# A change to a kernel

A Trainium2 kernel in raw Bass. Each change is traced through the code before it is run; then its result is given, and at the end why.

## The inputs

From the reference program:

~~~python
D_MODEL = 1024
BATCH = 1
SEQ = 1024
DEPTH = 1
EXPAND = 2
D_INNER = EXPAND * D_MODEL
D_CONV = D_INNER // 2
D_RET = D_INNER - D_CONV
RET_HEADS = 4
RET_QK_DIM = 256
RET_V_DIM = D_RET // RET_HEADS
CONV_WIDTH = 31
CHUNK = 128
ROPE_BASE = 10000.0
NORM_EPS = 1e-6
N_IN = 3 * D_CONV + 2 * RET_HEADS * RET_QK_DIM + 2 * D_RET
_first_inputs = first_inputs
_narrow_inputs = first_inputs
CHUNK_2 = 64
D_MIX = D_MODEL
HEAD_DIM = 64
GROUP_W = D_MIX // 4
A_GROUPS = GROUP_W // HEAD_DIM
A_BLOCK = 128
B_HEADS = GROUP_W // HEAD_DIM
B_PREV_CHUNKS = 8
B_BAND = (B_PREV_CHUNKS + 1) * CHUNK_2
REL_CLIP = 128
C_HEADS = GROUP_W // HEAD_DIM
IDX_HEADS = 8
IDX_DIM = 64
TOPK_MAX = 256
Q_BLOCK = 128
T5_BUCKETS = 32
T5_MAX_DIST = 128
N_MEM = 256
M_HEADS = GROUP_W // HEAD_DIM
DEEPNORM_ALPHA = (2 * DEPTH) ** 0.25
DEEPNORM_BETA = (8 * DEPTH) ** -0.25
LN_EPS = 1e-5
D_IN = sum(SPLITS)
_first_inputs_2 = second_inputs
_narrow_inputs_2 = second_inputs
CHUNK_3 = 64
D_FF = 2816
def setup_inputs(seed=0):
    out = dict(first_inputs(seed))
    for name, value in second_inputs(seed + 1).items():
        if name != "x":
            out[name + "_2"] = value
    for name, value in third_inputs(seed + 2).items():
        if name != "x":
            out[name + "_3"] = value
    return out
def setup_inputs(seed=0):
    import zlib
    import numpy as np
    out = dict(_drawn_inputs(seed))
    spreads = {}
    factors = {}
    for name, (base, spread) in spreads.items():
        noise = np.random.default_rng([zlib.crc32(name.encode()), seed]).standard_normal(out[name].shape)
        drawn = base * np.exp(spread * noise) if base else spread * noise
        out[name] = __import__('jax').numpy.asarray(drawn.astype(out[name].dtype))
    for name, factor in factors.items():
        out[name] = (out[name] * factor).astype(out[name].dtype)
    return out
~~~

## The kernel

This version passes the check below. Parts that the changes do not touch are left out, as marked.

~~~python
from contextlib import ExitStack
import numpy as np
import concourse.bass as bass
from concourse import mybir
F32 = mybir.dt.float32
F32R = mybir.dt.float32r
I32 = mybir.dt.int32
ACT = mybir.ActivationFunctionType
ALU = mybir.AluOpType
AXX = mybir.AxisListType.X
P = 128
S = 1024
D = 1024
KT = D // P
TT = S // P
HALF = 512
CONV_W = 31
PAD = CONV_W - 1
HEADS = 4
RET_DK = 256
# ... lines 21 to 26 left out
FT = D_FF // P
# ... lines 28 to 32 left out
COL = {}
# ... lines 34 to 37 left out
N_COLS = _at
# ... lines 39 to 44 left out
        self.eng, self.sem, self.n = eng, sem, 0
# ... lines 46 to 56 left out
def build(nc, a, out):
    top = ExitStack()
    held = []
    def sem(name):
        held.append(nc.alloc_semaphore(name))
        return held[-1]
# ... lines 63 to 66 left out
    def at(kb, name, shape, dt=F32):
        size = 4 * int(np.prod(shape[1:]))
        assert kb * 1024 + size <= 206 * 1024, (name, kb, size)
        return nc.alloc_sbuf_tensor_at(name, shape, dt, offset=17 * 1024 + int(kb * 1024))
    with top:
        cols = at(0, "cols", [P, N_COLS])
# ... lines 73 to 78 left out
        wt = at(5, "wt", [P, 2, KT, P])
        pair = [top.enter_context(nc.psum_tensor(f"pair{i}", [P, 2, HALF], F32)) for i in range(4)]
        def col(name, i=None, n=1):
            at, count = COL[name]
            return cols[:, at:at + count] if i is None else cols[:, at + i:at + i + n]
        def flat(pr):
            return pr[:, :, :].rearrange("p a b -> p (a b)")
        def half_slot(w, s):
            return w[:, s, 0:4, :].rearrange("p a b -> p (a b)")
# ... lines 88 to 94 left out
        uT = (u_hi, u_lo)
        aT = at(52, "aT", [P, KT, S + PAD])
# ... lines 97 to 113 left out
        glu_w = [sem(f"glu_w{s}") for s in range(2)]
        eps_set, u_hi_ok, u_lo_ok = sem("eps_set"), sem("u_hi_ok"), sem("u_lo_ok")
        with nc.Block() as block:
            @block.sync
            def _(sp):
                sp.dma_start(cols[:], a["cols"]).then_inc(consts_in, 16)
                sp.dma_start(ident[:], a["ident"]).then_inc(consts_in, 16)
                sp.dma_start(adab[:], bcast(a["ada_b"], 0, 3 * D)).then_inc(consts_in, 16)
                for k in range(KT):
                    if k >= 3:
                        sp.wait_ge(ada_used, k - 2)
                    sp.dma_start(ada[:, k % 3, :], a["ada_w"][k * P:(k + 1) * P, :]).then_inc(ada_in[k % 3], 16)
                first_tiles(sp, a["w_conv"], 0, glu_w)
            @block.scalar
            def _(act):
                act.dma_start(x_sb[:], a["x"].rearrange("(t p) d -> p t d", p=P)).then_inc(x_in, 16)
                act.wait_ge(consts_in, 48)
                nc.scalar.activation(cact[:], col("c"), ACT.Silu).then_inc(cact_done, 1)
# ... lines 132 to 139 left out
                nc.scalar.activation(rstd[:], ss[:], ACT.Sqrt, bias=eps6[:], scale=1.0 / D).then_inc(std_done, 1)
                act.wait_ge(diag_done, 1)
                for k in range(KT):
# ... lines 143 to 145 left out
                    nc.scalar.activation(u_raw[:, k % 2, :], flat(pair[(3 + k) % 4]), ACT.Identity,
                                         bias=msum[:, k:k + 1], scale=g1[:, k:k + 1]).then_inc(xt_free, 1)
            @block.vector
            def _(dve):
# ... lines 150 to 167 left out
                nc.vector.tensor_tensor(mod[:, D:2 * D], flat(pair[1]), adab[:, D:2 * D], ALU.add)
                chain.then(nc.vector.tensor_tensor(gate_bc[:], flat(pair[2]), adab[:, 2 * D:3 * D], ALU.add))
                for i in range(16):
                    chain.mark(nc.vector.tensor_tensor_reduce(
                        out=mod[:, i * P:(i + 1) * P], in0=mod[:, i * P:(i + 1) * P],
                        in1=ident[:], scale=1.0, scalar=0.0, op0=ALU.mult, op1=ALU.add,
# ... lines 174 to 177 left out
                for k in range(KT):
# ... lines 179 to 181 left out
                    nc.vector.tensor_tensor(u_lo[:, k, :], u_raw[:, k % 2, :], u_hi[:, k, :].bitcast(F32),
                                            ALU.subtract).then_inc(u_lo_ok, 1)
            @block.tensor
            def _(pe):
                for k in range(KT):
                    pe.wait_ge(cb_done, KT)
                    pe.wait_ge(ada_in[k % 3], 16 * (k // 3 + 1))
                    for n in range(6):
                        last = nc.tensor.matmul(pair[n // 2][:, n % 2, :], cb[:, k, :],
                                                ada[:, k % 3, n * HALF:(n + 1) * HALF],
# ... lines 192 to 206 left out
        def load_tiles(sp, src, first, n, ready, used, base):
            with sp.Fori(0, n // 2) as i:
                for s in range(2):
                    sp.wait_ge(used, i * 2 + (base + s + 1))
                    sp.dma_start(wt[:, s, :, :], src[bass.ds(i * 2 + (first + s), 1), :, :].rearrange(
                        "o p (k c) -> p (o k) c", k=KT)).then_inc(ready[s], 16)
        def multiply_tiles(pe, rhs, n, ready, done, free, base, evac_base, pairs=(0, 1)):
            with pe.Fori(0, n // 2) as i:
                for s in range(2):
                    pe.wait_ge(ready[s], i * 16 + (base // 2 + 1) * 16)
                    pe.wait_ge(free, i * 2 + (evac_base + s + 1))
                    for h in range(2):
                        for k in range(KT):
                            last = nc.tensor.matmul(pair[pairs[s]][:, h, :], wt[:, s, k, :],
                                                    rhs[:, k, h * HALF:(h + 1) * HALF],
                                                    start=(k == 0), stop=(k == KT - 1))
                    last.then_inc(done, 1)
        def split_tiles(pool, parts, n, ready, hi_ok, split, used, base):
            w_hi, w_lo = parts
            with pool.Fori(0, n // 2) as i:
                for s in range(2):
                    pool.wait_ge(ready[s], i * 16 + (base // 2 + 1) * 16)
                    pool.wait_ge(used, i * 2 + (base + s + 1))
                    nc.gpsimd.tensor_tensor(w_hi[:, s, :, :], wt[:, s, :, :],
# ... lines 231 to 233 left out
                    nc.gpsimd.tensor_tensor(w_lo[:, s, :, :], wt[:, s, :, :], w_hi[:, s, :, :].bitcast(F32),
                                            ALU.subtract).then_inc(split, 1)
        def products(bank, w, x, k, n_k, first=True, last=True):
            nc.tensor.matmul(bank, w[0], x[0], start=(first and k == 0), stop=False)
            nc.tensor.matmul(bank, w[0], x[1], start=False, stop=False)
            return nc.tensor.matmul(bank, w[1], x[0], start=False, stop=(last and k == n_k - 1))
        def multiply_split(pe, parts, rhs, n, split, done, free, base, evac_base, pairs=(0, 1)):
            with pe.Fori(0, n // len(pairs)) as i:
                for j, pr in enumerate(pairs):
                    pe.wait_ge(split, i * len(pairs) + (base + j + 3))
                    pe.wait_ge(free, i * len(pairs) + (evac_base + j + 1))
                    for h in range(2):
                        for k in range(KT):
                            last = products(pair[pr][:, h, :], [w[:, j % 2, k, :] for w in parts],
                                            [x[:, k, h * HALF:(h + 1) * HALF] for x in rhs], k, KT)
                    last.then_inc(done, 1)
        def load_rows(sp, src, first, n, ready, split):
            for n in range(first, n):
                if n >= 2:
                    sp.wait_ge(split, n + 1)
                sp.dma_start(half_slot(wt, n % 2), src(n)).then_inc(ready[n % 2], 16)
        def split_rows(pool, parts, n, ready, hi_ok, split, used):
            for n in range(n):
                s = n % 2
                pool.wait_ge(ready[s], 16 * (n // 2 + 1))
                pool.wait_ge(used, n + 1)
                nc.gpsimd.tensor_tensor(half_slot(parts[0], s), half_slot(wt, s),
                                        ones_col[:].broadcast_to([P, HALF]), ALU.mult).then_inc(hi_ok, 1)
                pool.wait_ge(hi_ok, n + 1)
                nc.gpsimd.tensor_tensor(half_slot(parts[1], s), half_slot(wt, s), half_slot(parts[0], s).bitcast(F32),
                                        ALU.subtract).then_inc(split, 1)
        def multiply_rows(pe, parts, x, n, split, used, done, free):
            for n in range(n):
                pe.wait_ge(split, n + 3)
                for t in range(TT):
                    if n >= KT and n % KT == 0:
                        pe.wait_ge(free, (n // KT - 1) * TT + t + 1)
                    last = products(pair[t // 2][:, t % 2, :], [u[:, n % KT, t * P:(t + 1) * P] for u in x],
                                    [half_slot(w, n % 2) for w in parts], n % KT, KT)
                    if n % KT == KT - 1:
                        last.then_inc(done, 1)
                if n % KT == KT - 1:
                    pe.wait_ge(done, (n // KT + 1) * TT)
# ... lines 277 to 424 stand in the diff
                    nc.vector.tensor_tensor(rot2[:], x2, sinT[:], ALU.mult).then_inc(rot_step, 1)
                    dve.wait_ge(rot_step, i * 6 + 1)
                    nc.vector.tensor_tensor(x1, x1, cosT[:], ALU.mult).then_inc(rot_step, 1)
                    dve.wait_ge(rot_step, i * 6 + 2)
                    nc.vector.tensor_tensor(x2, x2, cosT[:], ALU.mult).then_inc(rot_step, 1)
                    dve.wait_ge(rot_step, i * 6 + 3)
# ... lines 431 to 451 stand in the diff
        gate_c = at(181, "gate_c", [P, KT, P])
        state = at(185, "state", [P, HEADS, 2, RET_DK])
        scT = at(193, "scT", [P, HEADS, P])
        ret_mask = at(195, "ret_mask", [P, HEADS, P])
        kd = at(197, "kd", [P, HEADS, RET_DK])
        onorm = at(201, "onorm", [P, HEADS, RET_DK])
        dec = at(205, "dec", [P, 2 * HEADS])
        stat6 = at(205.125, "stat6", [P, HEADS, 6])
        mv = at(205.25, "mv", [P, HEADS, 2])
        rs = at(205.375, "rs", [P, 4, HEADS])
        qk_in = [sem(f"qk_in{s}") for s in range(2)]
        ret_in, gate_in, sc_mm, sc_ok = sem("ret_in"), sem("gate_in"), sem("sc_mm"), sem("sc_ok")
        kt_mm, kd_ok, o_mm, st_mm, st_ok = sem("kt_mm"), sem("kd_ok"), sem("o_mm"), sem("st_mm"), sem("st_ok")
        var_ok, rstd_ok, on_ok, ot_mm, ot_ok, gated = (sem("var_ok"), sem("rstd_ok"), sem("on_ok"), sem("ot_mm"),
                                                       sem("ot_ok"), sem("gated"))
        ret_dve = sem("ret_dve")
        pw_w = [sem(f"pw_w{s}") for s in range(2)]
        gamma = [1.0 - 2.0 ** (-5.0 - h) for h in range(HEADS)]
        with nc.Block() as block:
            @block.sync
            def _(sp):
                sp.dma_start(qk_c[:, 0, :, :], qk[:, :, 0:P].rearrange("k p s -> p k s")).then_inc(qk_in[0], 16)
                sp.dma_start(ret_mask[:], a["ret_mask"]).then_inc(ret_in, 16)
                sp.dma_start(dec[:], a["qk_dec"]).then_inc(ret_in, 16)
                for c in range(TT):
                    if c >= 2:
                        sp.wait_ge(o_mm, c - 1)
                    if c:
                        sp.dma_start(qk_c[:, c % 2, :, :], qk[:, :, c * P:(c + 1) * P].rearrange("k p s -> p k s"))\
                            .then_inc(qk_in[c % 2], 16)
                    if c:
                        sp.wait_ge(gated, c)
                    sp.dma_start(gate_c[:], gates[KT:2 * KT, :, c * P:(c + 1) * P].rearrange("k p s -> p k s"))\
                        .then_inc(gate_in, 16)
                    if c == 1:
                        first_tiles(sp, a["conv_pw"], 0, pw_w)
            @block.tensor
            def _(pe):
# ... lines 490 to 497 left out
                for c in range(TT):
# ... lines 499 to 518 left out
                    for h in range(HEADS):
                        vc = v[:, c, h * RET_DK:(h + 1) * RET_DK]
                        o = pair[2][:, h // 2, h % 2 * RET_DK:(h % 2 + 1) * RET_DK]
# ... lines 522 to 527 left out
                    if c < TT - 1:
                        pe.wait_ge(kd_ok, HEADS * (c + 1))
                        for h in range(HEADS):
                            if h or c:
                                pe.wait_ge(st_ok, HEADS * c + h)
                            for d in range(2):
                                last = nc.tensor.matmul(pair[3][:, 1, d * RET_DK:(d + 1) * RET_DK],
                                                        kd[:, h, d * P:(d + 1) * P], v[:, c, h * RET_DK:(h + 1) * RET_DK],
# ... lines 536 to 539 left out
            def _(act):
                act.wait_ge(ret_in, 32)
                def gains(c):
                    act.wait_ge(ot_mm, c + 1)
                    for j in range(KT):
                        nc.scalar.activation(yrT[:, j, c * P:(c + 1) * P], pair[0][:, j // 4, j % 4 * P:(j % 4 + 1) * P],
                                             ACT.Identity, bias=col("ret_gn_b", j), scale=col("ret_gn_g", j))\
                            .then_inc(ot_ok, 1)
                for c in range(TT):
                    if c < TT - 1:
# ... lines 550 to 552 left out
                        for h in range(HEADS):
                            nc.scalar.activation(kd[:, h, :], pair[1][:, h // 2, h % 2 * RET_DK:(h % 2 + 1) * RET_DK],
                                                 ACT.Copy, scale=dec[:, HEADS + h:HEADS + h + 1]).then_inc(kd_ok, 1)
# ... lines 556 to 597 left out
            def _(pool):
                for c in range(TT):
                    pool.wait_ge(ot_ok, KT * (c + 1))
                    pool.wait_ge(gate_in, 16 * (c + 1))
                    y = yrT[:, :, c * P:(c + 1) * P]
                    nc.gpsimd.tensor_tensor(y, y, gate_c[:], ALU.mult).then_inc(gated, 1)
# ... lines 604 to 617 left out
        with nc.Block() as block:
            @block.sync
            def _(sp):
                load_tiles(sp, a["conv_pw"], 2, KT - 2, pw_w, pw_split, 2)
            @block.gpsimd
            def _(pool):
                pool.sem_inc(pw_split, 2)
                split_tiles(pool, pw_parts, KT, pw_w, pw_hi, pw_split, pw_mm, 0)
            @block.tensor
            def _(pe):
                pe.sem_inc(pw_mm, 2)
# ... lines 629 to 649 left out
            def _(act):
# ... lines 651 to 656 left out
                nc.scalar.activation(inv[:], flat(pair[3]), ACT.Sqrt, bias=eps6[:]).then_inc(std_ok, 1)
                for k in range(KT):
                    act.wait_ge(scaled_ok, k + 1)
                    nc.scalar.activation(cT[:, k, :], cT[:, k, :], ACT.Silu, bias=col("conv_ln_b", k),
                                         scale=col("conv_ln_g", k)).then_inc(act_ok, 1)
                    act.wait_ge(act_ok, k + 1)
                    nc.scalar.activation(c_hi[:, k, :], cT[:, k, :], ACT.Copy).then_inc(c_hi_ok, 1)
# ... lines 664 to 669 left out
            def _(dve):
                dve.sem_inc(pw_out, 2)
                dve.wait_ge(mu_mm, 1)
                for k in range(KT):
                    nc.vector.tensor_tensor(cT[:, k, :], cT[:, k, :], flat(pair[2]), ALU.subtract).then_inc(cent_ok, 1)
# ... lines 675 to 677 left out
                for k in range(KT + 1):
# ... lines 679 to 681 left out
                    if k:
                        dve.wait_ge(c_hi_ok, k)
                        nc.vector.tensor_tensor(c_lo[:, k - 1, :], cT[:, k - 1, :], c_hi[:, k - 1, :].bitcast(F32),
                                                ALU.subtract).then_inc(c_lo_ok, 1)
                with dve.Fori(0, KT // 2) as i:
                    for s in range(2):
                        dve.wait_ge(pw_mm, i * 2 + (s + 3))
                        dve.wait_ge(cg_in[s], i * 16 + 16)
                        nc.vector.tensor_tensor(ycT[:, bass.ds(i * 2 + s, 1), :].rearrange("p o s -> p (o s)"),
                                                flat(pair[s]), cgate[:, s, :], ALU.mult).then_inc(pw_out, 1)
                dve.wait_ge(pw_out, 2 + KT)
        def project_out(tag, lhs, w_tile, w_order, w_loads, res_src, xt, tmp, small, g_bc, b_bc, g_src, b_src, dst,
# ... lines 694 to 708 left out
            with nc.Block() as block:
                @block.sync
                def _(sp):
                    for t in range(ring):
                        sp.dma_start(xt[:, t, :], res_src[t * P:(t + 1) * P, :]).then_inc(res_in[t], 16)
                    for i, (to, src, _) in enumerate(w_loads):
                        sp.dma_start(to, src).then_inc(out_w[i], 16)
                    if prefetch:
                        prefetch(sp)
                    for t in range(TT):
                        sp.wait_ge(h_ok, t + 1)
                        sp.dma_start(dst[t * P:(t + 1) * P, :], xt[:, t % ring, :]).then_inc(h_out, 16)
# ... lines 721 to 763 left out
                def evacuate(act, t):
                    act.wait_ge(tr_mm, t + 1)
                    nc.scalar.activation((hT[0] if parts else hT)[:, :, t * P:(t + 1) * P],
                                         flat(pair[2]).rearrange("p (k s) -> p k s", s=P), ACT.Copy).then_inc(tr_ok, 1)
                @block.scalar
                def _(act):
                    for i, (to, src) in enumerate(vecs):
                        act.dma_start(to[:], bcast(src, 0, D)).then_inc(vec_in, 16)
                    for t in range(TT):
                        if first_norm:
# ... lines 774 to 776 left out
                            nc.scalar.activation(sd, sq_, ACT.Sqrt, bias=eps6[:], scale=1.0 / D).then_inc(norm_sd, 1)
# ... lines 778 to 784 left out
                def _(dve):
                    chain = Count(dve, own)
                    dve.wait_ge(vec_in, 16 * len(vecs))
                    def low_part(t):
                        dve.wait_ge(tr_ok, t + 1)
                        nc.vector.tensor_tensor(hT[1][:, :, t * P:(t + 1) * P],
                                                flat(pair[2]).rearrange("p (k s) -> p k s", s=P),
                                                hT[0][:, :, t * P:(t + 1) * P].bitcast(F32),
                                                ALU.subtract).then_inc(lo_ok, 1)
# ... lines 794 to 872 left out
        with nc.Block() as block:
            @block.sync
            def _(sp):
                load_tiles(sp, a["w_ch2"], chan("iq", 2), 2, ix_w, ix_mm, 2)
                sp.wait_ge(ix_mm, 5)
                sp.dma_start(wt[:, 0, :, :], a["w_ch2"][chan("ik"), :, :].rearrange("p (k c) -> p k c", k=KT))\
                    .then_inc(ix_w[0], 16)
                load_tiles(sp, a["w_ch2"], 0, 16, p2_w, p2_mm, 0)
                load_tiles(sp, a["w_ch2"], 20, 4, p2_w, p2_mm, 16)
            @block.gpsimd
            def _(pool):
                pool.dma_start(w_row[:], a["w_row2"][:, :, NR:N_R2]).then_inc(row_in, 16)
                pool.dma_start(b_row[:], a["b_row2"]).then_inc(row_in, 16)
                pool.dma_start(mem_sb[:], a["mem"].rearrange("(m p) d -> p m d", p=P)).then_inc(mem_in, 16)
                pool.dma_start(w_km[:], a["w_km"].rearrange("o p k -> p o k")).then_inc(mem_in, 16)
                pool.dma_start(w_vm[:], a["w_vm"]).then_inc(mem_in, 16)
                pool.wait_ge(row_mm, TT)
                pool.dma_start(w_row[:], a["w_row2"][:, :, 0:NR]).then_inc(row2_in, 16)
                pool.wait_ge(row2_in, 16)
            @block.tensor
            def _(pe):
# ... lines 894 to 908 left out
                pe.sem_inc(ix_mm, 2)
# ... lines 910 to 918 left out
                pe.sem_inc(p2_mm, 2)
# ... lines 920 to 955 left out
            def _(act):
                def row_evacuation(step, n):
                    for t in range(TT):
                        j = step * TT + t
                        act.wait_ge(row_mm, j + 1)
                        nc.scalar.activation(row2[:, t, n * NR:(n + 1) * NR], pair[2 + j % 4 // 2][:, j % 2, 0:NR],
                                             ACT.Copy).then_inc(row_ok, 1)
                act.sem_inc(ix_out, 2)
                act.wait_ge(bq_ok, 1)
                for i in range(5):
                    o = chan("iq", i) if i < 4 else chan("ik")
                    act.wait_ge(ix_mm, i + 3)
                    nc.scalar.activation(chT[:, o, :], flat(pair[i % 2]), ACT.Identity, bias=col("b_in_2", o),
                                         scale=0.125 if i < 4 else 1.0).then_inc(ix_out, 1)
                row_evacuation(0, 1)
                for n, (t, g) in enumerate(logits):
# ... lines 972 to 975 left out
                    nc.scalar.activation(relu[:, n % 2, 0:w], flat(pair[n % 4])[:, 0:w], ACT.Relu).then_inc(relu_ok, 1)
                row_evacuation(1, 0)
                for m in range(2):
                    act.wait_ge(memT_mm, m + 1)
                    nc.scalar.activation(memT[:, :, m * P:(m + 1) * P],
                                         flat(pair[m]).rearrange("p (k s) -> p k s", s=P), ACT.Copy).then_inc(memT_ok, 1)
                for i in range(4):
                    act.wait_ge(kv_mm, i + 1)
                    nc.scalar.activation((kmT if i < 2 else vm)[:, i % 2, :], pair[2 + i // 2][:, i % 2, 0:MEM],
                                         ACT.Copy).then_inc(kv_ok, 1)
                act.wait_ge(acc_ok, len(logits))
                act.sem_inc(p2_out, 2)
                n = 0
                for name, count, func, scale in groups:
                    for i in range(count):
                        o = chan(name, i)
                        act.wait_ge(p2_mm, n + 3)
                        nc.scalar.activation(chT[:, o, :], flat(pair[n % 2]), func, bias=col("b_in_2", o),
                                             scale=scale).then_inc(p2_out, 1)
                        n += 1
            @block.vector
            def _(dve):
# ... lines 998 to 1020 left out
                done = 1
                for t in range(2, TT, 2):
                    pairs = [(topv[:, 8 * i:8 * i + 8], choice[:, SC_AT[t + i]:SC_AT[t + i] + (t + i + 1) * P])
                             for i in range(2)]
                    for n in range(TOPK // 8):
                        for best, sc in pairs:
                            if n:
                                dve.wait_ge(top_step, done - 1)
                            nc.vector.max(best, sc).then_inc(top_step, 1)
                            done += 1
                        for best, sc in pairs:
                            dve.wait_ge(top_step, done - 1)
# ... lines 1033 to 1035 left out
                    for _, sc in pairs:
                        dve.wait_ge(top_step, done - 1)
# ... lines 1038 to 1052 left out
            def _(sp):
                sp.dma_start(wsT[:], a["a_wsT"]).then_inc(a_in, 16)
                sp.dma_start(a_g_bc[:], bcast(a["a_ln_g"], 0, MEM)).then_inc(a_in, 16)
                sp.dma_start(a_b_bc[:], bcast(a["a_ln_b"], 0, MEM)).then_inc(a_in, 16)
                sp.dma_start(a_row[:], a["a_bs"]).then_inc(a_in, 16)
            @block.scalar
            def _(act):
                nc.scalar.activation(row2[:, :, 0:MEM], row2[:, :, 0:MEM], ACT.Gelu_apprx_tanh).then_inc(a_gelu, 1)
                act.wait_ge(a_mv, 1)
                nc.scalar.activation(sda, mva[:, :, 1], ACT.Sqrt, bias=eps5[:]).then_inc(a_sd, 1)
# ... lines 1063 to 1091 left out
            def _(pe):
                pe.wait_ge(ws_ok, 1)
                for c in range(2):
                    for t in range(TT):
                        pe.wait_ge(a_v_ok, t + 1)
                        for i in range(2):
                            g = 2 * c + i
                            o = pair[c][64 * i:64 * i + 64, t // 4, t % 4 * P:(t % 4 + 1) * P]
                            nc.tensor.matmul(o, ones_row[:, 0:64], a_row[:, g * P:(g + 1) * P], start=True, stop=False)
                            last = nc.tensor.matmul(o, row2[:, t, g * 64:(g + 1) * 64], wsT[:, g, :], start=False,
                                                    stop=True)
                        last.then_inc(a_mm, 1)
        def attention(tag, groups, s_ring, pt_ring, o_sb, small, loads, prefetch=None):
# ... lines 1105 to 1113 left out
            with nc.Block() as block:
                @block.sync
                def _(sp):
                    for to, src in loads[0]:
                        sp.dma_start(to, src).then_inc(bias_in, 16)
                    if prefetch:
                        prefetch(sp)
                @block.tensor
                def _(pe):
                    for n in range(n_items + 9):
                        if n < n_items:
                            g, t, h = items[n]
                            first, tiles = g["span"](t)
# ... lines 1127 to 1147 left out
                        if 0 <= m < n_items:
                            g, t, h = items[m]
                            u = m // 4
                            first, tiles = g["span"](t)
# ... lines 1152 to 1167 left out
                def _(act):
                    for n in range(n_items + 2):
                        if n < n_items:
# ... lines 1171 to 1175 left out
                            src = s_ring[:, n % 3, 0:w] if g["bias"] else flat(pair[n % 2])[:, 0:w]
# ... lines 1177 to 1179 left out
                        if 0 <= m < n_items:
# ... lines 1181 to 1184 left out
                            nc.scalar.activation(pt_ring[:, m % 2, 0:w], flat(pair[2])[:, 0:w], ACT.Copy).then_inc(pt_ok, 1)
# ... lines 1186 to 1293 left out
        with nc.Block() as block:
            @block.sync
            def _(sp):
                load_rows(sp, w_i, 2, KT, p3_w, p3_split)
                load_tiles(sp, a["w_ch3"], 0, 2 * KT, p3_w, p3_split, KT)
            @block.gpsimd
            def _(pool):
                pool.dma_start(masks[:], a["levels"]).then_inc(c3_in, 16)
                pool.dma_start(pool_inv[:], a["pool_inv"]).then_inc(c3_in, 16)
                pool.dma_start(pool_w[:], a["pool_w"]).then_inc(c3_in, 16)
                pool.sem_inc(p3_split, 2)
                split_rows(pool, p3_parts, KT, p3_w, p3_hi, p3_split, p3_mm)
                split_tiles(pool, p3_parts, 2 * KT, p3_w, p3_hi, p3_split, p3_mm, KT)
                pool.wait_ge(c3_in, 48)
            @block.tensor
            def _(pe):
                pe.sem_inc(p3_mm, 2)
                multiply_rows(pe, p3_parts, h3T, KT, p3_split, p3_mm, i_mm, i_out)
                pe.wait_ge(i_out, 4)
                multiply_split(pe, p3_parts, h3T, 2 * KT, p3_split, p3_mm, p3_out, KT, 0)
            @block.scalar
            def _(act):
                act.sem_inc(p3_out, 2)
                for t in range(TT):
                    act.wait_ge(i_mm, t + 1)
                    nc.scalar.activation(vi[:, t, :], pair[t // 2][:, t % 2, :], ACT.Copy).then_inc(i_out, 1)
# ... lines 1320 to 1377 left out
        with nc.Block() as block:
# ... lines 1379 to 1394 left out
            def _(act):
                for h in range(HEADS):
                    f = p3[:, FT3 + h, :]
                    act.wait_ge(pre_dve, 3 + 2 * (h + 1))
                    nc.scalar.activation(f, f, ACT.Ln).then_inc(pre_act, 1)
                for g in range(4):
                    act.wait_ge(pool_mm, g + 1)
                    nc.scalar.activation(y3T[:, g, :], flat(pair[g]), ACT.Copy, scale=col("pool_scale", g)).then_inc(pool_ok, 1)
            @block.tensor
            def _(pe):
                for g in range(4):
                    for h in range(2):
                        last = nc.tensor.matmul(pair[g][:, h, :], pool_w[:, g, :], p3[:, g, h * HALF:(h + 1) * HALF],
                                                start=True, stop=True)
                    last.then_inc(pool_mm, 1)
        with nc.Block() as block:
            @block.vector
            def _(dve):
                def merge(n):
                    h, kind = items[n]
# ... lines 1415 to 1421 left out
                    nc.vector.copy_predicated(score[:, h, :].rearrange("p (c s) -> p c s", s=P), m_,
                                              flat(pair[n % 4]).rearrange("p (c s) -> p c s", s=P)).then_inc(merged, 1)
                for n in range(len(items) + 3):
                    if n < len(items) and has_diff(items[n][1]):
                        h, kind = items[n]
# ... lines 1427 to 1436 left out
                    if 1 <= n <= len(items) and has_exp(items[n - 1][1]) and items[n - 1][1] != "end":
                        h, kind = items[n - 1]
# ... lines 1439 to 1451 left out
            def _(pool):
                for n, (h, kind) in enumerate(items):
                    if not has_diff(kind):
                        continue
                    pool.wait_ge(exp_ok, upto(n, has_exp))
                    if n >= 2 and upto(n - 2, has_mm):
                        pool.wait_ge(lv_mm, upto(n - 2, has_mm))
                    nc.gpsimd.tensor_tensor(ke[:, n % 2, :], kT3[:, h, :], dec_e[:, n % 2, :], ALU.mult).then_inc(ke_ok, 1)
            @block.scalar
            def _(act):
                def rows(n):
                    h, kind = items[n]
# ... lines 1464 to 1466 left out
                for n in range(len(items) + 2):
                    if n < len(items):
                        h, kind = items[n]
# ... lines 1470 to 1520 left out
            def _(sp):
                for k in (4, 6):
                    sp.dma_start(w_o3[:, k:k + 2, :], a["w_out3"][:, k:k + 2, :]).then_inc(wo3_early, 16)
# ... lines 1524 to 1613 left out
        with nc.Block() as block:
            @block.sync
            def _(sp):
                load_tiles(sp, a["w_up"], 2, 2 * FT - 2, up_w, up_split, 2)
                sp.wait_ge(up_split, 2 + 2 * FT)
                for n in range(2):
                    sp.dma_start(wt[:, n, :, :], a["w_down"][:, n, :].rearrange("p (k c) -> p k c", k=KT))\
                        .then_inc(dn_w[n], 16)
            @block.gpsimd
            def _(pool):
                pool.sem_inc(up_split, 2)
                split_tiles(pool, up_parts, 2 * FT, up_w, up_hi, up_split, up_mm, 0)
            @block.tensor
            def _(pe):
                pe.sem_inc(up_mm, 2)
                multiply_split(pe, up_parts, h4T, 2 * FT, up_split, up_mm, up_free, 0, 0, pairs=(0, 1, 2, 3))
            @block.scalar
            def _(act):
                w0, b0 = COL["conv_w_3"][0], COL["conv_b_3"][0]
                act.sem_inc(gelu_ok, 1)
                with act.Fori(0, FT // 2) as i:
                    for j in range(4):
                        act.wait_ge(up_mm, i * 4 + (j + 3))
                        act.wait_ge(g_ok, i * 2 + (j // 2 + 1))
                        nc.scalar.activation(ua[:, j, :], flat(pair[j]), ACT.Identity,
                                             bias=cols[:, bass.ds(i * 4 + (b0 + j), 1)],
                                             scale=cols[:, bass.ds(i * 4 + (w0 + 4 * FT + j), 1)]).then_inc(lin_ok, 1)
# ... lines 1641 to 1858 left out
        "w_conv": tiled(conv), "w_ch1": tiled(np.concatenate([w1[:, 2 * D:5 * D], w1[:, 6 * D:7 * D]], 1)),
        "w_v1": rows(w1[:, 5 * D:6 * D]), "conv_pw": tiled(x["conv_pw"][0]), "w_out": rows(x["w_out"][0]),
# ... lines 1861 to 1886 left out
~~~

## The check

Each version is built for the chip and then run in the instruction-level simulator with its race detector on. The run must end, and the outputs must be finite and agree with the reference within bounds. A version can fail by a data race, a semaphore race, a deadlock, NaN or inf, wrong values, a read of memory that it has not written, or a refusal by the build. The simulator fills memory that was never written with NaN and refuses most reads of bytes that still belong to an earlier tile. The race detector takes semaphore waits and drains, with what follows from them, as order. Queue order serves between TensorE's matmuls and transposes, except in the row-tile case below; on another engine it does not order a compute instruction's write after an earlier compute instruction's read, whatever the distance. It also counts as data races, when nothing orders them, two engines on one PSUM bank and 32-partition quadrant, reads included; two matmuls from different row tiles of one tiling mode into one bank and quadrant; and two Pool instructions in which different Q7 cores both read or both write the same 16 partitions, the cores being counted from each operand's start partition. A wait on an engine's compute instruction covers its earlier compute instructions. Most reads of SBUF or PSUM bytes last written under another tensor's name are refused, padding included.

## Change 1, to the kernel above

~~~diff
--- before.py
+++ after.py
@@ -277,148 +277,175 @@
                     pe.sem_inc(used, 1)
                 else:
                     last.then_inc(used, 1)
-        sig = at(101, "sig", [P, S])
-        w_parts = (at(85, "w_hi", [P, 2, KT, P], F32R), at(93, "w_lo", [P, 2, KT, P], F32R))
-        glu_hi, glu_split = sem("glu_hi"), sem("glu_split")
-        pr_w, pr_split = [sem(f"pr_w{s}") for s in range(2)], sem("pr_split")
-        def w_v(n):
-            return a["w_v1"][:, n % KT, n // KT * HALF:(n // KT + 1) * HALF]
-        glu_mm, glu_sig, glu_out = sem("glu_mm"), sem("glu_sig"), sem("glu_out")
-        sig_free = sem("sig_free")
+        w_parts = (at(185, "w_hi", [P, 2, KT, P], F32R), at(193, "w_lo", [P, 2, KT, P], F32R))
+        cosT = at(85, "cosT", [P, S])
+        sinT = at(89, "sinT", [P, S])
+        rot1 = at(93, "rot1", [P, S])
+        rot2 = at(97, "rot2", [P, S])
+        qk_st = at(101, "qk_st", [P, 4, S])
+        v = at(149, "v", [P, TT, D])
+        conv_acc = at(181, "conv_acc", [P, S])
+        sig = at(201, "sig", [P, S])
+        gates = nc.dram_tensor("gates", (2 * KT, P, S), F32, kind="Internal").ap()
+        qk = nc.dram_tensor("qk", (2 * KT, P, S), F32, kind="Internal").ap()
+        job_hi, job_lo, job_mm, evac = sem("job_hi"), sem("job_lo"), sem("job_mm"), sem("evac")
+        v_mm, trig_in, rot_step = sem("v_mm"), sem("trig_in"), sem("rot_step")
+        qk_out = [sem(f"qk_out{i}") for i in range(2)]
+        spilled = [sem(f"spilled{i}") for i in range(4)]
+        sig_ok, pad_ok, conv_step = sem("sig_ok"), sem("pad_ok"), sem("conv_step")
+        GLU, QK, VR, GT1 = 2 * KT, 2 * KT, 2 * KT, 2 * KT
+        V0 = GLU + QK
+        G0 = V0 + VR
+        N_JOBS = G0 + GT1
+        def is_row(n):
+            return V0 <= n < G0
+        def tile_of(n):
+            if n < GLU:
+                return a["w_conv"], n
+            if n < V0:
+                return a["w_ch1"], KT + n - GLU
+            m = n - G0
+            return a["w_ch1"], m if m < KT else 2 * KT + m
+        def whole(w, s):
+            return w[:, s, :, :].rearrange("p k c -> p (k c)")
+        def slot_view(w, n):
+            return half_slot(w, n % 2) if is_row(n) else whole(w, n % 2)
+        def pair_of(n):
+            return pair[n % 4]
+        def evacs(n):
+            if n < GLU:
+                return n // 2 + 1
+            if n < V0:
+                return KT + n - GLU + 1
+            if n < G0:
+                return KT + QK + TT * ((n - V0 + 1) // KT)
+            return KT + QK + 2 * TT + n - G0 + 1
         with nc.Block() as block:
             @block.sync
             def _(sp):
-                load_tiles(sp, a["w_conv"], 2, 2 * KT - 2, glu_w, glu_split, 2)
-                sp.wait_ge(glu_split, 2 + 2 * KT)
-                load_rows(sp, w_v, 0, 2, pr_w, pr_split)
+                for n in range(2, N_JOBS):
+                    sp.wait_ge(job_lo, n - 1)
+                    if is_row(n):
+                        m = n - V0
+                        src = a["w_v1"][:, m % KT, m // KT * HALF:(m // KT + 1) * HALF]
+                    else:
+                        t, i = tile_of(n)
+                        src = t[i, :, :]
+                    sp.dma_start(slot_view(wt, n), src).then_inc(glu_w[n % 2], 16)
+                    i = (n - 6 - GLU) // 2
+                    if n >= GLU + 6 and n % 2 == 0 and i < KT:
+                        sp.wait_ge(rot_step, 6 * i + 6)
+                        sp.dma_start(qk[2 * i:2 * i + 2, :, :].rearrange("o p s -> p o s"),
+                                     qk_st[:, 2 * (i % 2):2 * (i % 2) + 2, :]).then_inc(qk_out[i % 2], 16)
             @block.gpsimd
             def _(pool):
-                pool.sem_inc(glu_split, 2)
-                split_tiles(pool, w_parts, 2 * KT, glu_w, glu_hi, glu_split, glu_mm, 0)
+                for n in range(N_JOBS):
+                    pool.wait_ge(job_hi, n + 1)
+                    nc.gpsimd.tensor_tensor(slot_view(w_parts[1], n), slot_view(wt, n),
+                                            slot_view(w_parts[0], n).bitcast(F32), ALU.subtract).then_inc(job_lo, 1)
             @block.tensor
             def _(pe):
-                pe.sem_inc(glu_mm, 2)
-                def tile(i, s, first):
-                    pe.wait_ge(glu_split, 3 + s if first else i * 2 + (5 + s))
-                    if not first:
-                        pe.wait_ge(glu_sig if s == 0 else glu_out, i + 1)
+                for n in range(N_JOBS):
+                    pe.wait_ge(job_lo, n + 1)
+                    if is_row(n):
+                        m = n - V0
+                        for t in range(TT):
+                            if m == 0:
+                                pe.wait_ge(evac, evacs(V0 - 4 + t // 2))
+                            if m == KT:
+                                pe.wait_ge(evac, evacs(V0 - 1) + t + 1)
+                            last = products(pair[t // 2][:, t % 2, :], [u[:, m % KT, t * P:(t + 1) * P] for u in uT],
+                                            [half_slot(w, n % 2) for w in w_parts], m % KT, KT)
+                            if m % KT == KT - 1:
+                                last.then_inc(v_mm, 1)
+                        if m % KT == KT - 1:
+                            pe.wait_ge(v_mm, (m // KT + 1) * TT)
+                            pe.sem_inc(job_mm, 1)
+                        else:
+                            last.then_inc(job_mm, 1)
+                        continue
+                    if G0 <= n < G0 + 4:
+                        pe.wait_ge(evac, evacs(V0 + KT - 1) + 2 * (n % 4) + 2)
+                    elif n >= 4:
+                        pe.wait_ge(evac, evacs(n - 4))
                     for h in range(2):
                         for k in range(KT):
-                            last = products(pair[s][:, h, :], [w[:, s, k, :] for w in w_parts],
+                            last = products(pair_of(n)[:, h, :], [w[:, n % 2, k, :] for w in w_parts],
                                             [x[:, k, h * HALF:(h + 1) * HALF] for x in uT], k, KT)
-                    last.then_inc(glu_mm, 1)
-                for s in range(2):
-                    tile(0, s, True)
-                with pe.Fori(0, KT - 1) as i:
-                    for s in range(2):
-                        tile(i, s, False)
+                    last.then_inc(job_mm, 1)
             @block.scalar
             def _(act):
-                with act.Fori(0, KT) as i:
-                    act.wait_ge(glu_mm, i * 2 + 3)
-                    act.wait_ge(sig_free, i + 1)
-                    nc.scalar.activation(sig[:], flat(pair[0]), ACT.Sigmoid).then_inc(glu_sig, 1)
-            @block.vector
-            def _(dve):
-                nc.vector.memset(aT[:, :, 0:PAD], 0.0)
-                dve.sem_inc(sig_free, 1)
-                with dve.Fori(0, KT) as i:
-                    dve.wait_ge(glu_sig, i + 1)
-                    dve.wait_ge(glu_mm, i * 2 + 4)
-                    nc.vector.tensor_tensor(aT[:, bass.ds(i, 1), PAD:], flat(pair[1]), sig[:],
-                                            ALU.mult).then_inc(glu_out, 1)
-                    dve.wait_ge(glu_out, i + 1)
-                    dve.sem_inc(sig_free, 1)
-        v = at(149, "v", [P, TT, D])
-        qk_st = at(101, "qk_st", [P, 4, S])
-        conv_acc = at(181, "conv_acc", [P, S])
-        stage = at(185, "stage", [P, S])
-        cosT = at(189, "cosT", [P, S])
-        sinT = at(193, "sinT", [P, S])
-        rot1 = at(197, "rot1", [P, S])
-        rot2 = at(201, "rot2", [P, S])
-        gates = nc.dram_tensor("gates", (2 * KT, P, S), F32, kind="Internal").ap()
-        qk = nc.dram_tensor("qk", (2 * KT, P, S), F32, kind="Internal").ap()
-        v_mm, v_out, trig_in, qk_ok, qk_out = sem("v_mm"), sem("v_out"), sem("trig_in"), sem("qk_ok"), sem("qk_out")
-        pr_mm, pr_out, spilled, pr_hi = sem("pr_mm"), sem("pr_out"), sem("spilled"), sem("pr_hi")
-        conv_step, rot_step = sem("conv_step"), sem("rot_step")
-        NV = 2 * KT
-        order = [(0, 8), (24, 8), (8, 8), (16, 8)]
-        with nc.Block() as block:
-            @block.sync
-            def _(sp):
-                load_rows(sp, w_v, 2, NV, pr_w, pr_split)
-                n = NV
-                for first, count in order:
-                    load_tiles(sp, a["w_ch1"], first, count, pr_w, pr_split, n)
-                    n += count
-            @block.gpsimd
-            def _(pool):
-                pool.sem_inc(pr_split, 2)
-                split_rows(pool, w_parts, NV, pr_w, pr_hi, pr_split, pr_mm)
-                split_tiles(pool, w_parts, 4 * KT, pr_w, pr_hi, pr_split, pr_mm, NV)
-            @block.tensor
-            def _(pe):
-                pe.sem_inc(pr_mm, 2)
-                multiply_rows(pe, w_parts, uT, NV, pr_split, pr_mm, v_mm, v_out)
-                pe.wait_ge(v_out, 2 * TT)
-                n = NV
-                for first, count in order:
-                    multiply_split(pe, w_parts, uT, count, pr_split, pr_mm, pr_out, n, n - NV)
-                    n += count
-            @block.scalar
-            def _(act):
+                def high_part(n):
+                    act.wait_ge(glu_w[n % 2], 16 * (n // 2 + 1))
+                    if n >= 2:
+                        act.wait_ge(job_mm, n - 1)
+                    nc.scalar.activation(slot_view(w_parts[0], n), slot_view(wt, n), ACT.Copy).then_inc(job_hi, 1)
                 act.dma_start(cosT[:], a["cosT"]).then_inc(trig_in, 16)
                 act.dma_start(sinT[:], a["sinT"]).then_inc(trig_in, 16)
-                act.sem_inc(pr_out, 2)
-                for j in range(2 * TT):
-                    act.wait_ge(v_mm, j + 1)
-                    nc.scalar.activation(v[:, j % TT, j // TT * HALF:(j // TT + 1) * HALF],
-                                         pair[j % TT // 2][:, j % 2, :], ACT.Copy).then_inc(v_out, 1)
-                with act.Fori(0, KT) as i:
-                    for s in range(2):
-                        act.wait_ge(pr_mm, i * 2 + (NV + s + 3))
-                        nc.scalar.activation(stage[:], flat(pair[s]), ACT.Silu).then_inc(pr_out, 1)
-                        act.wait_ge(pr_out, i * 2 + (s + 3))
-                        act.dma_start(gates[bass.ds(i * 2 + s, 1), :, :].rearrange("o p s -> p (o s)"),
-                                      stage[:]).then_inc(spilled, 16)
-                        act.wait_ge(spilled, i * 32 + (16 * s + 16))
-                def spill(i):
-                    act.wait_ge(rot_step, 6 * i + 6)
-                    act.dma_start(qk[2 * i:2 * i + 2, :, :].rearrange("o p s -> p o s"),
-                                  qk_st[:, 2 * (i % 2):2 * (i % 2) + 2, :]).then_inc(qk_out, 16)
-                for i in range(KT):
-                    for s in range(2):
-                        act.wait_ge(pr_mm, 2 * i + (NV + 2 * KT + s + 3))
+                high_part(0)
+                high_part(1)
+                for n in range(N_JOBS):
+                    if n < GLU:
+                        act.wait_ge(job_mm, n + 1)
+                        if n % 2 == 0:
+                            i = n // 2
+                            if i:
+                                act.wait_ge(evac, i)
+                            nc.scalar.activation(sig[:], flat(pair_of(n)), ACT.Sigmoid).then_inc(sig_ok, 1)
+                    elif n < V0:
+                        i, s = divmod(n - GLU, 2)
+                        act.wait_ge(job_mm, n + 1)
+                        if n == GLU:
+                            act.wait_ge(evac, KT)
                         if i >= 2:
-                            act.wait_ge(qk_out, 16 * (i - 1))
-                        nc.scalar.activation(qk_st[:, 2 * (i % 2) + s, :], flat(pair[s]), ACT.Copy,
-                                             scale=1.0 if i < KT // 2 else RET_DK ** -0.5).then_inc(pr_out, 1)
-                    if i:
-                        spill(i - 1)
-                spill(KT - 1)
-                act.wait_ge(qk_out, 16 * KT)
+                            act.wait_ge(qk_out[i % 2], 16 * (i // 2))
+                        nc.scalar.activation(qk_st[:, 2 * (i % 2) + s, :], flat(pair_of(n)), ACT.Copy,
+                                             scale=1.0 if i < KT // 2 else RET_DK ** -0.5).then_inc(evac, 1)
+                    elif n < G0:
+                        m = n - V0
+                        if m % KT == KT - 1:
+                            for t in range(TT):
+                                act.wait_ge(v_mm, m // KT * TT + t + 1)
+                                nc.scalar.activation(v[:, t, m // KT * HALF:(m // KT + 1) * HALF],
+                                                     pair[t // 2][:, t % 2, :], ACT.Copy).then_inc(evac, 1)
+                    else:
+                        m = n - G0
+                        act.wait_ge(job_mm, n + 1)
+                        if m < 4:
+                            act.wait_ge(qk_out[m // 2], 16 * (KT // 2))
+                        else:
+                            act.wait_ge(spilled[m % 4], 16 * (m // 4))
+                        nc.scalar.activation(qk_st[:, m % 4, :], flat(pair_of(n)), ACT.Silu).then_inc(evac, 1)
+                        act.wait_ge(evac, evacs(n))
+                        act.dma_start(gates[m, :, :], qk_st[:, m % 4, :]).then_inc(spilled[m % 4], 16)
+                    if n + 2 < N_JOBS:
+                        high_part(n + 2)
+                for slot in range(4):
+                    act.wait_ge(spilled[slot], 16 * (2 * KT // 4))
             @block.vector
             def _(dve):
                 wcol, bcol = COL["conv_w"][0], COL["conv_b"][0]
-                N_TAP = 2 * CONV_W
-                def tap(i, j):
-                    for n, lo in enumerate((HALF, 0)):
-                        done = i * N_TAP + (2 * j + n)
-                        x = aT[:, bass.ds(i, 1), lo + j:lo + j + HALF].rearrange("p o s -> p (o s)")
+                taps = [(i, j, n) for i in range(KT) for j in range(CONV_W) for n in range(2)]
+                at_tap = [0]
+                def half_taps(count):
+                    for i, j, n in taps[at_tap[0]:at_tap[0] + count]:
+                        done = (i * CONV_W + j) * 2 + n
+                        lo = (HALF, 0)[n]
+                        x = aT[:, i, lo + j:lo + j + HALF]
                         acc = conv_acc[:, lo:lo + HALF]
-                        w = cols[:, bass.ds(i * CONV_W + (wcol + j), 1)]
+                        w = cols[:, wcol + i * CONV_W + j:wcol + i * CONV_W + j + 1]
+                        if done >= 2:
+                            dve.wait_ge(conv_step, done - 1)
                         if j == 0:
-                            nc.vector.tensor_scalar(acc, x, w, cols[:, bass.ds(i + bcol, 1)], ALU.mult,
+                            nc.vector.tensor_scalar(acc, x, w, cols[:, bcol + i:bcol + i + 1], ALU.mult,
                                                     ALU.add).then_inc(conv_step, 1)
                             continue
-                        dve.wait_ge(conv_step, done - 1)
-                        dst = acc if j < CONV_W - 1 else \
-                            aT[:, bass.ds(i, 1), PAD + lo:PAD + lo + HALF].rearrange("p o s -> p (o s)")
+                        dst = acc if j < CONV_W - 1 else aT[:, i, PAD + lo:PAD + lo + HALF]
                         nc.vector.scalar_tensor_tensor(dst, x, w, acc, ALU.mult, ALU.add).then_inc(conv_step, 1)
+                    at_tap[0] = min(at_tap[0] + count, len(taps))
                 def rotate(i):
                     x1, x2 = qk_st[:, 2 * (i % 2), :], qk_st[:, 2 * (i % 2) + 1, :]
-                    dve.wait_ge(pr_out, i * 2 + (2 + 2 * KT + 2))
+                    dve.wait_ge(evac, KT + 2 * i + 2)
                     if i:
                         dve.wait_ge(rot_step, i * 6)
                     nc.vector.tensor_tensor(rot1[:], x1, sinT[:], ALU.mult).then_inc(rot_step, 1)
@@ -431,21 +458,22 @@
                     nc.vector.tensor_tensor(x1, x1, rot2[:], ALU.subtract).then_inc(rot_step, 1)
                     dve.wait_ge(rot_step, i * 6 + 4)
                     nc.vector.tensor_tensor(x2, x2, rot1[:], ALU.add).then_inc(rot_step, 1)
-                looped = 6
-                with dve.Fori(0, looped) as i:
-                    for j in range(CONV_W):
-                        tap(i, j)
-                    dve.wait_ge(conv_step, i * N_TAP + N_TAP)
+                nc.vector.memset(aT[:, :, 0:PAD], 0.0).then_inc(pad_ok, 1)
+                dve.wait_ge(pad_ok, 1)
+                for i in range(KT):
+                    dve.wait_ge(sig_ok, i + 1)
+                    dve.wait_ge(job_mm, 2 * i + 2)
+                    nc.vector.tensor_tensor(aT[:, i, PAD:], flat(pair_of(2 * i + 1)), sig[:],
+                                            ALU.mult).then_inc(evac, 1)
+                    dve.wait_ge(evac, i + 1)
+                    if i < KT - 1:
+                        half_taps(22)
                 dve.wait_ge(trig_in, 32)
-                taps = [(i, j) for i in range(looped, KT) for j in range(CONV_W)]
-                share = -(-len(taps) // KT)
                 for i in range(KT):
-                    for n, (k, j) in enumerate(taps[i * share:(i + 1) * share]):
-                        if j == 0:
-                            dve.wait_ge(conv_step, k * N_TAP)
-                        tap(k, j)
                     rotate(i)
-                dve.wait_ge(conv_step, KT * N_TAP)
+                    half_taps(16)
+                half_taps(len(taps))
+                dve.wait_ge(conv_step, len(taps))
                 dve.wait_ge(rot_step, 6 * KT)
         yrT = at(20, "yrT", [P, KT, S])
         qk_c = at(85, "qk_c", [P, 2, 2 * KT, P])
~~~

### Trace

1. Hunks in order.
   - Allocation: `w_parts` moves to KiB 185-201, `cosT`/`sinT`/`rot1`/`rot2` to 85-101, and `sig` to 201. `qk_st` stays at 101, `v` at 149 and `conv_acc` at 181. `stage` goes. New semaphores are `job_hi`, `job_lo`, `job_mm`, `evac`, `sig_ok`, `pad_ok`, two `qk_out` and four `spilled`.
   - Helpers: 64 jobs, with GLU 0-15, QK 16-31, V rows 32-47 and gates 48-63. `pair_of(n)` is n%4.
   - sync: one load loop plus the qk spills.
   - gpsimd: low parts only.
   - tensor: one unrolled loop in place of two blocks.
   - scalar: high parts, sigmoid, evacuations and gate stores.
   - vector: GLU multiply, convolution half-taps and rotation. The tap loop is unrolled.

2. Space. `aT` takes 8·1054·4 = 33728 bytes from 52 KiB = 53248, so it ends at 86976. `cosT` begins at 87040, which is clear. `rot2` ends at 101, `qk_st` at 117, `v` at 181, `conv_acc` at 185, the parts at 193 and 201, and `sig` at 205. The limit is 206. The addresses of `u_hi`/`u_lo` are on unseen lines. Every range used here was also written by the old pair of blocks while `uT` was live, so no new overlap with `uT` follows. Each of these tensors is written under its new name before it is read.

3. Weight ring. Is `wt` overwritten too soon? SP for n=2 has `sp.wait_ge(job_lo, n - 1)` = 1, so job 0's low part is done, and that pool instruction had waited for `job_hi` 1. Both readers of slot 0 are finished. For n=63 the wait is 62, which is job 61. Semaphore `glu_w[n % 2]` must reach 16·(n//2+1). Tiles 0 and 1 were loaded by `first_tiles`, and load n+2 starts only after load n was consumed, so the count is never filled by a younger DMA.

4. `w_hi` and `w_lo`. `high_part(n)` waits `job_mm` ≥ n-1, meaning job n-2 is multiplied. PE job n-2 waited `job_lo` n-1, so the pool's read of the old `w_hi` is also past. The pool's write of `w_lo` follows `job_hi`, which inherits that wait. Pool operands all start at partition 0, so the cores stay on their own partitions. Row jobs use `half_slot` in all three buffers, so no unwritten half is read. The scalar Copy into an F32R part is legal as far as the printed lines tell: `c_hi` is written the same way and bitcast back.

5. GLU banks. PE job 4 (pair 0) waits `evacs(0)` = 1, the vector multiply that follows `sig_ok` 1, so both the sigmoid's and the multiply's reads are over. Job 5 waits 1 and job 6 waits 2. Job 19 waits `evacs(15)` = 8. For `sig`, scalar waits `evac` ≥ i before overwriting it, which is the multiply i-1. No access is left loose.

6. Could `evac`, incremented by two engines, be met by the wrong one? The vector engine contributes exactly 8. Scalar at n=16 does `act.wait_ge(evac, KT)` before its first increment. From then on only scalar increments: QK job n gives n-7, so job 16 gives 9 and job 31 gives 24. V evacuations give 25-40 and gate m gives 41+m. These match `evacs`. For job 47 the pe `sem_inc(job_mm, 1)` comes after `v_mm` ≥ 16, so `job_mm` stays ordered too.

7. V rows. At m=0, t=0..7 wait `evacs(28..31)` = 21..24, and pairs 28%4..31%4 = 0..3 match t//2. At m=8, the wait is 24+t+1, the first-half copy of that bank. Gate job 48 waits `evacs(39)`+2 = 34, which covers t=0,1, both banks of pair 0. Job 51 waits 40 and job 52 waits `evacs(48)` = 41. Bank conflicts are excluded at each handover. `start` is true only at m%8 = 0, one group per bank.

8. QK ring and deadlock. Scalar at job 20 waits `qk_out[0]` ≥ 16. SP issues spill 0 at n=22, after load 22, which needs `job_lo` 21. That needs `high_part(20)`, issued at the end of scalar iteration 18, before the blocked one. Rotation 0 needs `evac` 10, jobs 16 and 17, which are earlier. In general job 16+2i waits for spill i-2 at SP n=18+2i, needing `job_lo` of job 16+2i, whose high part was issued at iteration 14+2i. For i=7, job 30 needs spill 5 at n=32, load 32 needs job 30's low part from iteration 28, and rotation 5 needs `evac` 20. Spill 7 falls at n=36 and nothing ahead of it depends on it. No cycle exists.

9. Row boundary. Iteration 39 of scalar waits `v_mm` 1..8, and PE job 39's high part came at iteration 37. PE job 40's high part came at 38, and its banks free as iteration 39 copies. `high_part(41)` needs `job_mm` 40, supplied by pe's increment after job 39. Iteration 47 and job 48 follow the same pattern.

10. Gates. Slots 0,1 wait `qk_out[0]` ≥ 64, four even spills; slots 2,3 wait `qk_out[1]` ≥ 64. Those spills waited `rot_step` 6i+6, so rotation reads are past. For m=4 the wait is `spilled[0]` ≥ 16, and m=15 waits `spilled[3]` ≥ 48. The store waits `evac`. The end waits are 64 on each slot. `tile_of` gives w_ch1 tiles 8-23 for q/k, then 0-7 and 24-31 for the gates, the old order.

11. Convolution. Is the tap wait enough without the old per-channel waits? Tap number `done` waits `done - 1`, so numbers up to done-2 are complete, the same half's previous tap. At j=30 n=0, columns 542-1053 are written. The uncovered j=29 n=1 reads 29-540, which is disjoint. At j=30 n=1, columns 30-541 are written, and j=29 n=0, which read column 541, is covered. The next channel's j=0 write of `conv_acc` also waits now, since the wait precedes the branch. 22 half-taps after multiply i reach channel (22(i+1)-1)//62, never above i: 154 after GLU, 282 after the rotations, and the remainder ends at 496, the last wait.

12. Rotation uses unchanged lines: i waits `rot_step` 6i, then `evac` 8+2i+2, exactly jobs 16+2i and 17+2i. `trig_in` reaches 32 before the first. The pad memset is fenced by `pad_ok`. Block end: scalar has waited for `job_mm` 64 and all gate stores, and vector for its own counts, so `yrT` and `qk_c` may take over the bytes.

13. Remaining doubt: whether unseen lines still name `pr_*` or `stage` cannot be settled from the printed text. The riskiest new access is the in-order scalar queue blocking on `qk_out` while SP blocks on `rot_step`; it is closed by `high_part(n + 2)` running two jobs ahead of the load that precedes the spill. No fault was met, so the forecast is a pass.

Verdict before the run: it passes the check (chance of passing: 85 in 100).

### Result

The version passed the check.

## Why change 1 passed

A near version failed with a semaphore race:

~~~text
SemaphoreRace: Activation (I-3772) waits for semaphore $131 spilled >= 16, which can be met by Activation (I-3742) (incremented it to 16) and also by Activation (I-3766) (incremented it to 64): on hardware the wait may pass after either.
~~~

From that version to this one (the hunks that bear on the fault; 3 others are left out):

~~~diff
--- before.py
+++ after.py
@@ -290,6 +290,8 @@
         qk = nc.dram_tensor("qk", (2 * KT, P, S), F32, kind="Internal").ap()
         job_hi, job_lo, job_mm, evac = sem("job_hi"), sem("job_lo"), sem("job_mm"), sem("evac")
-        v_mm, trig_in, rot_step, qk_out = sem("v_mm"), sem("trig_in"), sem("rot_step"), sem("qk_out")
-        sig_ok, gate_ok, spilled, conv_step = sem("sig_ok"), sem("gate_ok"), sem("spilled"), sem("conv_step")
+        v_mm, trig_in, rot_step = sem("v_mm"), sem("trig_in"), sem("rot_step")
+        qk_out = [sem(f"qk_out{i}") for i in range(2)]
+        spilled = [sem(f"spilled{i}") for i in range(4)]
+        sig_ok, pad_ok, conv_step = sem("sig_ok"), sem("pad_ok"), sem("conv_step")
         GLU, QK, VR, GT1 = 2 * KT, 2 * KT, 2 * KT, 2 * KT
         V0 = GLU + QK
@@ -411,13 +413,14 @@
                         act.wait_ge(job_mm, n + 1)
                         if m < 4:
-                            act.wait_ge(qk_out, 16 * KT)
+                            act.wait_ge(qk_out[m // 2], 16 * (KT // 2))
                         else:
-                            act.wait_ge(spilled, 16 * (m - 3))
+                            act.wait_ge(spilled[m % 4], 16 * (m // 4))
                         nc.scalar.activation(qk_st[:, m % 4, :], flat(pair_of(n)), ACT.Silu).then_inc(evac, 1)
                         act.wait_ge(evac, evacs(n))
-                        act.dma_start(gates[m, :, :], qk_st[:, m % 4, :]).then_inc(spilled, 16)
+                        act.dma_start(gates[m, :, :], qk_st[:, m % 4, :]).then_inc(spilled[m % 4], 16)
                     if n + 2 < N_JOBS:
                         high_part(n + 2)
-                act.wait_ge(spilled, 16 * 2 * KT)
+                for slot in range(4):
+                    act.wait_ge(spilled[slot], 16 * (2 * KT // 4))
             @block.vector
             def _(dve):
~~~

The easiest place to break is the reuse of `qk_st` slots by the gate stores. Up to four stores can be in flight before job 52 (m=4) overwrites slot 0, and DMAs need not finish in issue order.

The near version counted them all on one `spilled` and waited `16 * (m - 3)`, which is 16 at m=4. The message says I-3772's wait for 16 can be met by I-3742 (to 16) and by I-3766 (to 64). Likely these are the stores of m=0 and m=3. A mix of partial increments from store 0 and later stores could release slot 0 while its own store still reads it.

Here `spilled[m % 4]` with `16 * (m // 4)` leaves one store per semaphore. The store of m+4 is issued only after the wait that saw store m complete, and the final loop waits 64 on each slot. The rule is a skill page's: the Trainium skill's DMA page asks for one semaphore per in-flight slot, not one per stream. The old kernel was safe on one `spilled` because it waited for each store before the next.

On a chip. No chip run of this version is shown, and a pass in the simulator leaves that open.

The trace in hindsight. The forecast was right. Step 10 decided it with the right values: `spilled[0]` ≥ 16 at m=4, `spilled[3]` ≥ 48 at m=15, 64 on each at the end. It never said that each semaphore has only one store in flight; step 3 argued that for `glu_w` alone, and step 13 named a deadlock as the main risk instead.

Step 12 is false in "Rotation uses unchanged lines" and "i waits `rot_step` 6i, then `evac`": the `evac` wait is a changed line, it comes first, and `rot_step` is waited only `if i:`. Its values, 10+2i and 6i, recount correctly. Step 10's "the old order" holds only within the gates and within q/k: the old `order` list ran the gate tiles 0-7 and 24-31 before the q/k tiles 8-23.

Steps 2, 4 and 13 leaned on left-out lines for `uT`, F32R and old names; the pass settles these for the build and simulator.

To carry over. When DMA stores from a ring of buffers share a counting semaphore, check whether several are in flight at a wait for a partial count; if so, a later store can meet it, and one semaphore per slot, with the next store issued only after that slot's wait, closes it.
